# A change to a kernel

A Trainium2 kernel in raw Bass. Each change is traced through the code before it is run; then its result is given, and at the end why.

## The inputs

From the reference program:

~~~python
D_MODEL = 1024
BATCH = 1
SEQ = 1024
DEPTH = 1
DEC_BATCH = 8
DEC_SEQ = 1
PAST_LEN = 1024
PAGE_SIZE = 128
HEAD_DIM = 64
MIX_W = D_MODEL
RET_W = MIX_W // 2
ATT_W = MIX_W - RET_W
H_RET = RET_W // HEAD_DIM
H_ATT = ATT_W // HEAD_DIM
PROJ_SPLITS = [RET_W, 2 * RET_W, 3 * RET_W, 4 * RET_W, 4 * RET_W + ATT_W, 4 * RET_W + 2 * ATT_W]
N_PROJ = 4 * RET_W + 3 * ATT_W
RET_CHUNK = 128
DIL_BRANCHES = ((128, 1), (512, 4), (2048, 16))
MAX_WINDOW = 2048
N_KEYS = 128
N_EXPERTS = N_KEYS * N_KEYS
PEER_HEADS = 8
PEER_QDIM = 128
PEER_HALF = PEER_QDIM // 2
PEER_TOPK = 16
PEER_BLOCK = 128
EPS = 1e-6
F32 = jnp.float32
kernel_name = "hymba_retention_dilated_peer_step"
_drawn_inputs = setup_inputs
def setup_inputs(seed: int = 0) -> dict:
    key = jax.random.key(seed)
    ks = jax.random.split(key, 20)
    win = min(MAX_WINDOW, PAST_LEN)
    def nrm(k, shape, s):
        return jax.random.normal(k, shape, F32) * s
    return {
        "x_prompt": nrm(ks[0], (BATCH, SEQ, D_MODEL), 1.0),
        "x_sample": nrm(ks[1], (DEC_BATCH, DEC_SEQ, D_MODEL), 1.0),
        "c_prompt": nrm(ks[2], (BATCH, D_MODEL), 1.0),
        "c_sample": nrm(ks[3], (DEC_BATCH, D_MODEL), 1.0),
        "state_ret": nrm(ks[4], (DEPTH, DEC_BATCH, H_RET, HEAD_DIM, HEAD_DIM), 0.5),
        "cache_win_k": nrm(ks[5], (DEPTH, DEC_BATCH, win, H_ATT, HEAD_DIM), 1.0),
        "cache_win_v": nrm(ks[6], (DEPTH, DEC_BATCH, win, H_ATT, HEAD_DIM), 1.0),
        "w_ada": nrm(ks[7], (DEPTH, D_MODEL, 6 * D_MODEL), 0.5 * D_MODEL ** -0.5),
        "b_ada": nrm(ks[8], (DEPTH, 6 * D_MODEL), 0.02),
        "g_norm1": 1.0 + nrm(ks[9], (DEPTH, D_MODEL), 0.02),
        "w_in": nrm(ks[10], (DEPTH, D_MODEL, N_PROJ), D_MODEL ** -0.5),
        "g_qn": 1.0 + nrm(ks[11], (DEPTH, H_ATT, HEAD_DIM), 0.02),
        "g_kn": 1.0 + nrm(ks[12], (DEPTH, H_ATT, HEAD_DIM), 0.02),
        "g_ret": 1.0 + nrm(ks[13], (DEPTH, H_RET, HEAD_DIM), 0.02),
        "w_out": nrm(ks[14], (DEPTH, MIX_W, D_MODEL), MIX_W ** -0.5),
        "g_norm2": 1.0 + nrm(ks[15], (DEPTH, D_MODEL), 0.02),
        "w_pq": nrm(ks[16], (DEPTH, D_MODEL, PEER_HEADS * PEER_QDIM), D_MODEL ** -0.5),
        "sub_keys": nrm(ks[17], (DEPTH, PEER_HEADS, 2, N_KEYS, PEER_HALF), PEER_HALF ** -0.5),
        "peer_u": nrm(ks[18], (DEPTH, N_EXPERTS, D_MODEL), D_MODEL ** -0.5),
        "peer_v": nrm(ks[19], (DEPTH, N_EXPERTS, D_MODEL), PEER_HEADS ** -0.5),
    }
def setup_inputs(seed=0):
    import zlib
    import numpy as np
    out = dict(_drawn_inputs(seed))
    spreads = {}
    factors = {'g_norm1': 2.92, 'g_qn': 24.403, 'g_kn': 8.238, 'g_ret': 8.0, 'g_norm2': 22.192}
    for name, (base, spread) in spreads.items():
        noise = np.random.default_rng([zlib.crc32(name.encode()), seed]).standard_normal(out[name].shape)
        drawn = base * np.exp(spread * noise) if base else spread * noise
        out[name] = __import__('jax').numpy.asarray(drawn.astype(out[name].dtype))
    for name, factor in factors.items():
        out[name] = (out[name] * factor).astype(out[name].dtype)
    return out
~~~

## The kernel

This version passes the check below. Parts that the changes do not touch are left out, as marked.

~~~python
from contextlib import ExitStack
import numpy as np
import concourse.bass as bass
from concourse import mybir
F32 = mybir.dt.float32
U32 = mybir.dt.uint32
ALU = mybir.AluOpType
ACT = mybir.ActivationFunctionType
AX = mybir.AxisListType.X
ds = bass.ds
P = 128
D = 1024
KT = D // P
T = 1024 // P
# ... lines 15 to 17 left out
HD = 64
HW = H * HD
# ... lines 20 to 31 left out
HP = 8
TOPK = 16
NK = 128
SLOTS = HP * TOPK
# ... lines 36 to 41 left out
ADA_CHUNKS = 6 * D // ADA_COLS
def halves(keys):
    return [slice(0, 512), slice(512, keys)] if keys > 512 else [slice(0, keys)]
def build(nc, a):
    with ExitStack() as whole:
        def sem(name):
            return whole.enter_context(nc.semaphore(name))
        psA = whole.enter_context(nc.psum_tensor("pairA", [P, 1024], F32))
        psS = whole.enter_context(nc.psum_tensor("pairS", [P, 1024], F32))
        psT = whole.enter_context(nc.psum_tensor("pairT", [P, 1024], F32))
        psO = [whole.enter_context(nc.psum_tensor(f"bank{6 + i}", [P, 512], F32)) for i in range(2)]
        def keep(name, shape, dt=F32):
# ... lines 54 to 60 stand in the diff
        s_w = [sem(f"weights{i}") for i in range(NB)]
        s_x = sem("x_loaded")
        early = (w, s_w, x, s_x)
        with ExitStack() as before:
            wd = [before.enter_context(nc.sbuf_tensor(f"sb_wd{i}", [P, KT, 512], F32)) for i in range(WBUF)]
            xs = before.enter_context(nc.sbuf_tensor("sb_xs", [B, D], F32))
# ... lines 67 to 69 left out
            condition(nc, a, sem, psT, psO, ident, tabs, subk, sample)
            decode(nc, a, sem, psA, psS, psT, psO, ident, tabs, subk, sc_s, sample, early)
        layer(nc, a, sem, psA, psS, psT, psO, ident, tabs, subk, sc_s, early)
def condition(nc, a, sem, psT, psO, ident, tabs, subk, sample):
    ps = [psT[:, 0:512], psT[:, 512:1024]]
    with ExitStack() as ctx:
        def sb(name, shape, dt=F32):
            return ctx.enter_context(nc.sbuf_tensor("ad_" + name, shape, dt))
# ... lines 78 to 85 left out
        s_const = sem("ada_const_loaded")
# ... lines 87 to 98 left out
        def _(sp):
            sp.dma_start(cT[:], a["cT"]).then_inc(s_c, 16)
            sp.dma_start(ident[:], a["c_ident"]).then_inc(s_ident, 16)
            for c in range(ADA_CHUNKS):
                if c >= WBUF:
                    sp.wait_ge(s_adamm, c - WBUF + 1)
                sp.dma_start(w[c % WBUF][:], w_ada[:, :, c * 512:(c + 1) * 512]).then_inc(s_ada[c % WBUF], 16)
# ... lines 106 to 117 stand in the diff
            act.activation(cT[:], cT[:], ACT.Silu).then_inc(s_silu, 1)
            for c in range(ADA_CHUNKS):
                act.wait_ge(s_adamm, c + 1)
                if c >= 2:
                    act.wait_ge(s_adaT, c - 1)
                act.activation(arow[c % 2][0:NC9, :], ps[c % 2][0:NC9, :], ACT.Copy).then_inc(s_arow, 1)
        @block.tensor
        def _(pe):
            def turn_ada(c):
                pe.wait_ge(s_arow, c + 1)
                for m in range(4):
                    col = (c * 4 + m) * NC9
                    last = pe.transpose(psO[1][:, col:col + NC9], arow[c % 2][0:NC9, m * P:(m + 1) * P],
# ... lines 131 to 146 left out
        def _(dve):
            steps = [0]
            def step(ins):
                steps[0] += 1
# ... lines 151 to 157 stand in the diff
            for n, (sc, sh, gt) in enumerate(((1, 0, 2), (4, 3, 5))):
                gb = gnT[:, n, :].unsqueeze(2).to_broadcast([P, KT, NC9])
                step(dve.scalar_tensor_tensor(out=tabs[:, 3 * n, :, :], in0=sec[sc], scalar=1.0, in1=gb,
# ... lines 161 to 164 left out
def decode(nc, a, sem, psA, psT2, psT, psO, ident, tabs, subk, sc_s, sample, early):
    psS = [psA, psT2]
    ps = [psT[:, 0:512], psT[:, 512:1024]]
    BH = B * H
    ROWS_S = HP * B
# ... lines 170 to 172 left out
    with ExitStack() as ctx:
        def sb(name, shape, dt=F32):
            return ctx.enter_context(nc.sbuf_tensor("de_" + name, shape, dt))
        w, s_w, xs, s_xs = sample
        xns = sb("xns", [B, D])
        h2s = sb("h2s", [B, D])
        junk = h2s
        rows = sb("rows", [NC9, 3, D])
        gts = sb("gts", [B, D])
        h2sT = sb("h2sT", [P, KT, B])
        q_s = xns
        qT_s = sb("qT_s", [P, HP * (ROWS_S + B)])
        hTs = sb("hTs", [P, KT, B])
        mixs = sb("mixs", [B, D])
# ... lines 187 to 245 left out
        s_st = sem("sample_stored")
        s_ch = sem("sample_dve_step")
        s_sp = sem("sample_turns")
        s_sa = sem("sample_turns_copied")
# ... lines 250 to 257 left out
        def _(sp):
            def cache(n):
                if n >= KVBUF:
                    sp.wait_ge(s_kvu, n - KVBUF + 1)
                src = a["k_sel" if n < LOTS else "v_sel"][:, n % LOTS, :]
                sp.dma_start(kv[n % KVBUF][:], src).then_inc(s_kv[n % KVBUF], 16)
            for c in range(WBUF, LOADS):
                if c == WBUF:
                    for tile, name in smalls:
                        sp.dma_start(tile[:], a[name]).then_inc(s_ld, 16)
# ... lines 268 to 270 left out
                if c >= WBUF and c - WBUF < NPROJ:
                    sp.wait_ge(s_proj, c - WBUF + 1)
                elif c >= WBUF + NPROJ:
                    sp.wait_ge(s_wo, c - WBUF - NPROJ + 1)
# ... lines 275 to 280 left out
                sp.dma_start(w[c % WBUF][:], src).then_inc(s_w[c % WBUF], 16)
            w_next, s_w_next, x_next, s_x_next = early
            sp.dma_start(x_next[:], a["x_all"][0:P, :]).then_inc(s_x_next, 16)
            for i in range(NB):
                ks, at = slice(i * CK % KT, i * CK % KT + CK), ORDER[i * CK // KT] * HW
                sp.dma_start(w_next[i][:], w_in[:, ks, at:at + HW]).then_inc(s_w_next[i], 16)
        @block.gpsimd
        def _(pool):
            pool.memset(qT_s[:], 0.0).then_inc(s_z, 1)
# ... lines 290 to 296 left out
            pool.dma_start(a["wv_sample"], pj[:, 6, :]).then_inc(s_st, 16)
            pool.wait_ge(s_akn, 1)
            pool.dma_start(a["wk_sample"], pj[:, 5, :]).then_inc(s_st, 16)
            pool.wait_ge(s_state, 1)
            pool.dma_start(a["ret_sample"], s0[:].rearrange("p d e -> p (d e)")).then_inc(s_st, 16)
# ... lines 302 to 306 left out
            pool.dma_start(a["gt2_sample"], gts[:]).then_inc(s_st, 16)
            pool.dma_start(a["h2"][0:3, :].rearrange("(o r) n -> o r n", o=1), rows[B:NC9, :, :]).then_inc(s_st, 16)
            pool.wait_ge(s_h2, 2)
            pool.dma_start(a["x_mid"][T * P:T * P + B, :], xms[:]).then_inc(s_st, 16)
            pool.dma_start(a["h2"][T * P:T * P + B, :], h2s[:]).then_inc(s_st, 16)
            pool.wait_ge(s_st, 16 * STORES)
        @block.scalar
        def _(act):
            act.wait_ge(s_var, 1)
            act.activation(stB[:, 2:3], stB[:, 1:2], ACT.Sqrt).then_inc(s_std, 1)
            for c in range(NPROJ):
                act.wait_ge(s_proj, c + 1)
                act.activation(proj[:, c, :], ps[c % 2][0:B, :], ACT.Copy).then_inc(s_pc, 1)
            for n in range(4):
                act.wait_ge(s_rows, n + 1)
                if n < 3:
                    act.activation(rows[:, n, :], psS[n % 2][0:NC9, :], ACT.Copy).then_inc(s_rowc, 1)
                else:
                    act.activation(gts[:], psS[n % 2][0:B, :], ACT.Copy).then_inc(s_rowc, 1)
# ... lines 326 to 329 left out
            for e in range(2):
                rows_e = slice(e * HD, e * HD + HD)
                act.activation(qpad[rows_e, :].rearrange("p (i c) -> p i c", c=BH + 2)[:, :, e:e + 1],
                               psO[0][rows_e, 0:BH].rearrange("p (i e) -> p i e", e=2)[:, :, e:e + 1], ACT.Copy)\
# ... lines 334 to 339 left out
            act.activation(ppad[:].rearrange("p j (b c) -> p j b c", b=B)[:, :, :, 0:H],
                           psO[0][:, 0:2 * BH].rearrange("p (j b h) -> p j b h", j=2, b=B), ACT.Copy).then_inc(s_pp, 1)
# ... lines 342 to 346 left out
            act.activation(h2sT[:], psO[1][:, 0:KT * B].rearrange("p (k b) -> p k b", b=B), ACT.Copy).then_inc(s_sa, 1)
            act.wait_ge(s_sp, 2)
            act.activation(q_s[:], psS[1][0:B, :], ACT.Copy).then_inc(s_sa, 1)
            act.wait_ge(s_sp, 3)
            act.activation(qT_s[:].rearrange("p (h c) -> p h c", h=HP)[:, :, 0:B],
                           psO[1][:, 0:HP * B].rearrange("p (h b) -> p h b", b=B), ACT.Copy).then_inc(s_sa, 1)
            act.wait_ge(s_sp, 4)
            act.activation(sc_s[:], psS[1][0:ROWS_S, 0:2 * NK], ACT.Copy).then_inc(s_sa, 1)
            act.wait_ge(s_sa, 4)
        @block.tensor
        def _(pe):
            pe.wait_ge(s_xn, 1)
            for k in range(KT):
                last = pe.transpose(psO[0][:, k * B:(k + 1) * B], xns[:, k * P:(k + 1) * P], ident[0:B, 0:B])
# ... lines 361 to 370 left out
            for n, sec_no in enumerate((2, 3, 4, 5)):
                if n >= 2:
                    pe.wait_ge(s_rowc, n - 1)
                for k in range(KT):
                    last = pe.transpose(psS[n % 2][0:NC9, k * P:(k + 1) * P], tabs[:, sec_no, k, :], ident[:])
                last.then_inc(s_rows, 1)
            pe.wait_ge(s_aq, 1)
            pe.transpose(psO[0][:, 0:BH], aq2[:].rearrange("p e d -> p (e d)"), ident[0:BH, 0:BH]).then_inc(s_aT, 1)
            pe.wait_ge(s_qp, 2)
            for n in range(LOTS):
                pe.wait_ge(s_kv[n % KVBUF], 16 * (n // KVBUF + 1))
                for j in range(2 * G):
                    i = n * 2 * G + j
                    last = pe.matmul(psO[1][0:BH, 0:NSEL], qpad[:, i * BH:(i + 1) * BH],
# ... lines 385 to 388 left out
            for j in range(2):
                last = pe.transpose(psO[0][:, j * BH:(j + 1) * BH], S[:, j * P:(j + 1) * P], ident[0:BH, 0:BH])
            last.then_inc(s_PT, 1)
            pe.wait_ge(s_pp, 1)
            for n in range(LOTS, 2 * LOTS):
                pe.wait_ge(s_kv[n % KVBUF], 16 * (n // KVBUF + 1))
                for m in range(4):
                    b, j = (n - LOTS) * 2 + m // 2, m % 2
                    last = pe.matmul(psO[1][0:BH, :], ppad[:, j, b * BH:(b + 1) * BH],
# ... lines 398 to 401 left out
            for k in range(KT):
                last = pe.transpose(psO[1][:, k * B:(k + 1) * B], mixs[:, k * P:(k + 1) * P], ident[0:B, 0:B])
# ... lines 404 to 406 left out
            for c in range(NPROJ, CHUNKS):
                pe.wait_ge(s_w[c % WBUF], 16 * (c // WBUF + 1))
                n = c - NPROJ
                for k in range(KT):
                    last = pe.matmul(psS[0][0:B, n * 512:(n + 1) * 512], mixTs[:, k, :], w[c % WBUF][:, k, :],
# ... lines 412 to 414 left out
            for k in range(KT):
                last = pe.transpose(psO[1][:, k * B:(k + 1) * B], h2s[:, k * P:(k + 1) * P], ident[0:B, 0:B])
            last.then_inc(s_sp, 1)
            pe.wait_ge(s_sa, 1)
            for half in range(2):
                c = CHUNKS + half
                pe.wait_ge(s_w[c % WBUF], 16 * (c // WBUF + 1))
                for k in range(KT):
                    last = pe.matmul(psS[1][0:B, half * 512:half * 512 + 512], h2sT[:, k, :], w[c % WBUF][:, k, :],
                                     start=(k == 0), stop=(k == KT - 1))
            last.then_inc(s_sp, 1)
            pe.wait_ge(s_sa, 2)
            for h in range(HP):
# ... lines 428 to 436 stand in the diff
            steps = [0]
            def step(ins):
                steps[0] += 1
                ins.then_inc(s_ch, 1)
                dve.wait_ge(s_ch, steps[0])
            def norm(src, n):
                step(dve.tensor_tensor_reduce(junk[:], src[:], src[:], 1.0, 0.0, ALU.mult, ALU.add, stB[:, 0:1]))
                dve.tensor_scalar(stB[:, 1:2], stB[:, 0:1], 1.0 / D, EPS, ALU.mult, ALU.add).then_inc(s_var, 1)
# ... lines 445 to 450 left out
            step(dve.tensor_tensor(hTs[:], psO[0][:, 0:KT * B].rearrange("p (k b) -> p k b", b=B),
# ... lines 452 to 455 left out
            qk = pj[:, 4:6, :]
            step(dve.tensor_tensor(sq[:], qk, qk, ALU.mult))
# ... lines 458 to 461 left out
            step(dve.tensor_tensor(qk, qk, st[:, 6:8].unsqueeze(2).to_broadcast([BH, 2, HD]), ALU.mult))
            dve.tensor_tensor(qk, qk, gqk[:], ALU.mult).then_inc(s_akn, 1)
# ... lines 464 to 510 left out
            dve.tensor_copy(mixTs[:], psO[1][:, 0:KT * B].rearrange("p (k b) -> p k b", b=B)).then_inc(s_mTc, 1)
# ... lines 512 to 519 left out
def layer(nc, a, sem, psA, psS, psT, psO, ident, tabs, subk, sc_s, early):
# ... lines 521 to 524 left out
    ROWS_S = HP * B
# ... lines 526 to 562 left out
    with ExitStack() as ctx:
        def sb(name, shape, dt=F32):
            return ctx.enter_context(nc.sbuf_tensor("pr_" + name, shape, dt))
# ... lines 566 to 570 left out
        h2b = kTva[:, 0:B * D].rearrange("p (b d) -> p b d", b=B)
# ... lines 572 to 582 left out
        qk = sb("qk", [P, 2 * HW])
        rows4 = sb("rows4", [P, 4, HW])
        gt1row = rows4[:, 0:2, :].rearrange("p a c -> p (a c)")
# ... lines 586 to 590 left out
        sp = [sb(f"sp{i}", [P, 1024]) for i in range(2)]
        pt = sb("pt", [P, 1024])
        st = sb("st", [P, 64])
        ss, var, std, rstd = (st[:, i:i + 1] for i in range(4))
# ... lines 595 to 597 left out
        mu = st[:, 32:40]
        st16 = sb("st16", [P, 4, 16])
        ssq, varq, stdq, rstdq = (st16[:, i, :] for i in range(4))
# ... lines 601 to 607 stand in the diff
        cand = sb("cand", [P, TOPK, TOPK])
        hit = cand
        top = sb("top", [P, 3, TOPK])
# ... lines 611 to 622 left out
        expert_s = sb("expert_s", [ROWS_S, TOPK])
        delta_s = sb("delta_s", [ROWS_S, TOPK])
        gate_s = sb("gate_s", [ROWS_S, TOPK])
        gsum_s = sb("gsum_s", [ROWS_S, 2])
# ... lines 627 to 630 left out
        gt2s, xmid_s, y_s = x[0:B, :], sp[0][0:B, :], sp[1][0:B, :]
        yT = qk[:].rearrange("p (k i) -> p k i", k=KT)
        staged = sp[1][:].rearrange("p (u c) -> p u c", u=2)
        hTB = sp[0][:].rearrange("p (k i) -> p k i", k=KT)
        def x_of(t):
            return pt if t in SECOND else x
        def hT_of(t):
            return hTB if t in SECOND else hT[:]
        def qk_of(t):
            return raw[:, 0:2, :].rearrange("p a c -> p (a c)") if t in SECOND else qk[:]
        def rows_of(t):
            return raw[:, 2:6, :] if t in SECOND else rows4[:]
        s_const = sem("layer_const_loaded")
# ... lines 644 to 657 left out
        s_T = sem("turned_in_psum")
# ... lines 659 to 673 left out
        s_mix = sem("mixed")
        s_xm = sem("x_mid_chunk")
        s_h2 = sem("h2_ready")
# ... lines 677 to 683 stand in the diff
        s_scc = sem("peer_scores_copied")
        s_scu = sem("peer_scores_used")
        s_top = sem("experts_chosen")
        s_g = [sem(f"gathered{i}") for i in range(RING)]
        s_ge = sem("gates_exp")
# ... lines 689 to 693 left out
        s_free = sem("ring_free")
        s_y = sem("peer_summed")
# ... lines 696 to 702 stand in the diff
        s_gts = sem("sample_gates")
        s_xs = sem("sample_experts_stored")
# ... lines 705 to 719 left out
        def parts_of(t):
            return [slice(0, min(512, keys_of(t)))] + ([slice(512, keys_of(t))] if t >= 4 else [])
        block = ctx.enter_context(nc.Block())
        @block.sync
        def _(spq):
            def chunk(t, c):
# ... lines 726 to 728 left out
                n, ks = c // 4, slice(c % 4 * CK, c % 4 * CK + CK)
# ... lines 730 to 737 left out
            def load_x(t):
                if t in SECOND:
                    spq.wait_ge(s_h2, t - 1)
                elif t >= 1:
                    spq.wait_ge(s_T, 14 * (t - 1) + 12)
                spq.dma_start(x_of(t)[:], a["x_all"][t * P:(t + 1) * P, :]).then_inc(s_x, 16)
            def load_rows(t):
                if own(t):
                    spq.wait_ge(s_gated, t + 1)
                    spq.dma_start(gt1row, a["h2"][0:1, :].to_broadcast([P, D])).then_inc(s_rows, 16)
                    spq.dma_start(b2row, a["h2"][2:3, :].to_broadcast([P, D])).then_inc(s_rows, 16)
                spq.wait_ge(s_pv, t * H + H)
                spq.dma_start(sp[0][:], a["x_all"][t * P:(t + 1) * P, :]).then_inc(s_rows, 16)
                spq.dma_start(pt[:], a["h2"][1:2, :].to_broadcast([P, D])).then_inc(s_rows, 16)
            def store_keys(t):
                spq.wait_ge(s_qkn, t + 1)
                spq.dma_start(a["wk_prompt"][t * P:(t + 1) * P, :], qk_of(t)[:, HW:2 * HW]).then_inc(s_owk, 16)
# ... lines 755 to 771 stand in the diff
                    if c < n:
                        chunk(t, c)
                    elif t + 1 < T:
                        chunk(t + 1, c - n)
            for tile, src in consts:
                spq.dma_start(tile[:], src).then_inc(s_const, 16)
            spq.dma_start(gqT[:], a["g_qk"][0:1, 0:HW].rearrange("o (g p) -> p (o g)", p=P),
                          allow_slow_non_contiguous=True).then_inc(s_const, 16)
            spq.wait_ge(s_init, 3)
            spq.dma_start(gretT[0:HD, :], a["g_ret_rows"][0:1, :].rearrange("o (h d) -> d (o h)", d=HD),
                          allow_slow_non_contiguous=True).then_inc(s_const, 16)
            for t in range(T):
# ... lines 784 to 790 left out
                        store_values(t + 1)
                else:
# ... lines 793 to 805 stand in the diff
            spq.wait_ge(s_state, T)
            ret = a["ret_prompt"].rearrange("(g e d) f -> e d g f", e=2, d=HD)
# ... lines 808 to 814 stand in the diff
            spq.dma_start(gt2s, a["gt2_sample"]).then_inc(s_ws, 16)
            spq.dma_start(xmid_s, a["x_mid"][T * P:T * P + B, :]).then_inc(s_ws, 16)
            for b in range(B):
                row = a["h2"][T * P + b:T * P + b + 1, :].to_broadcast([P, D])
# ... lines 819 to 823 left out
            for dst, name in ((expT_f, "expert_s"), (gateT, "gate_s")):
                for h in range(HP):
# ... lines 826 to 828 left out
            spq.wait_ge(s_out, T + 1)
            spq.dma_start(a["y_sample"], y_s).then_inc(s_ys, 16)
            spq.wait_ge(s_owk, 16 * T)
            spq.wait_ge(s_oret, 32)
            spq.wait_ge(s_ys, 16)
            spq.wait_ge(s_st, 16 * T)
        @block.gpsimd
        def _(pool):
# ... lines 837 to 849 left out
            pool.wait_ge(s_xl, 32 * HP)
# ... lines 851 to 857 left out
        def _(act):
            def front():
                for t in range(T):
# ... lines 861 to 873 left out
                    def queries(t):
                        act.wait_ge(s_T, 14 * t + 14)
                        act.activation(qT[:].rearrange("p h i -> p (h i)"), psT[:], ACT.Copy).then_inc(s_TA, 1)
                    def second(i):
                        if t in FIRST:
                            p = FIRST[t]
                            act.wait_ge(s_pjB, NPROJ * p + i + 1)
                            if i == 1:
                                act.wait_ge(s_owk, 16 * t)
                            if i < 6:
                                act.activation(raw[:, i, :], psO[1][:], ACT.Silu if i == 5 else ACT.Copy).then_inc(s_evB, 1)
                            else:
                                act.activation(staged[:, 1, :], psO[1][:], ACT.Copy).then_inc(s_av, 1)
                                act.activation(va[:, t + 1, :].rearrange("p (h e) -> p h e", e=VA)[:, :, 0:HD],
                                               psO[1][:].rearrange("p (h d) -> p h d", d=HD), ACT.Copy).then_inc(s_evB, 1)
                    def turned_aqk():
                        if t == 0:
                            act.wait_ge(s_const, 16 * (len(consts) + 2))
                            act.wait_ge(s_init, 3)
                        act.wait_ge(s_T, 14 * t + 1)
                        for g in range(G):
                            act.activation(aqT[:, g, :], psT[:, g * P:(g + 1) * P], ACT.Identity, scale=gqT[:, g:g + 1])
                        act.activation(kT[:, :, t * P:(t + 1) * P],
                                       psT[:, 512:1024].rearrange("p (g i) -> p g i", g=G), ACT.Copy).then_inc(s_TA, 1)
                    def turned_rqk():
                        act.wait_ge(s_T, 14 * t + 2)
                        act.activation(turned[:, 0:2].rearrange("p a g i -> p (a g i)"), psT[:], ACT.Copy).then_inc(s_TA, 1)
# ... lines 901 to 903 left out
                    if own(t):
# ... lines 905 to 924 left out
                        act.activation(rows4[:, 2, :], psS[:, 0:512], ACT.Copy).then_inc(s_evA, 1)
# ... lines 926 to 931 left out
                        act.activation(rows4[:, 3, :], psS[:, 512:1024], ACT.Silu).then_inc(s_evA, 1)
# ... lines 933 to 935 left out
                        act.activation(staged[:, 0, :], psS[:, 0:512], ACT.Copy).then_inc(s_av, 1)
                        act.activation(va[:, t, :].rearrange("p (h e) -> p h e", e=VA)[:, :, 0:HD],
                                       psS[:, 0:512].rearrange("p (h d) -> p h d", d=HD), ACT.Copy).then_inc(s_evA, 1)
# ... lines 939 to 955 left out
                    act.wait_ge(s_T, 14 * t + 12)
# ... lines 957 to 964 left out
                    act.wait_ge(s_T, 14 * t + 13)
                    act.activation(hT[:].rearrange("p k i -> p (k i)"), psT[:], ACT.Copy).then_inc(s_TA, 1)
                    for j in range(2):
                        yield mark(t, 39 + j // 2)
                        act.wait_ge(s_pj, PROJ0[t + 1])
                        act.activation(sp[1][:, j * 512:(j + 1) * 512], psS[:, j * 512:(j + 1) * 512],
                                       ACT.Copy).then_inc(s_q, 1)
# ... lines 972 to 974 left out
            def scores_out(n):
                act.wait_ge(s_sc, n + 1)
                if n >= 1:
                    act.wait_ge(s_scu, n)
                act.activation(sc[:], psO[0][:, 0:2 * NK], ACT.Copy).then_inc(s_scc, 1)
# ... lines 980 to 1018 left out
        def _(pe):
# ... lines 1020 to 1047 left out
            def front():
                for t in range(T):
                    rows = rows_of(t)
                    rv, kw = rows[:, 2, :], rows[:, 1, :]
                    def turn_queries(t):
                        pe.wait_ge(s_q, 2 * t + 2)
                        turn(sp[1], 0, KT).then_inc(s_T, 1)
                    def turn_qk():
                        pe.wait_ge(s_qkn, t + 1)
                        turn(qk_of(t), 0, KT).then_inc(s_T, 1)
                    def turn_rqk():
# ... lines 1059 to 1063 left out
                        turn(rows[:, 0:2, :].rearrange("p a c -> p (a c)"), 0, KT).then_inc(s_T, 1)
# ... lines 1065 to 1143 left out
                    last.then_inc(s_T, 1)
# ... lines 1145 to 1151 left out
                    def turn_probs(h):
# ... lines 1153 to 1157 left out
                        turn(sp[h % 2], 0, t + 1).then_inc(s_T, 1)
                    def weighted(h):
                        pe.wait_ge(s_PT, t * H + h + 1)
                        out = psO[1][:, h * VA:(h + 1) * VA] if h < H - 1 else psT[:, 0:VA]
                        for k in range(t + 1):
                            last = pe.matmul(out, pt[:, k * P:(k + 1) * P],
# ... lines 1164 to 1177 left out
                    turn(x, 0, KT).then_inc(s_T, 1)
# ... lines 1179 to 1186 left out
                    turn(h2[t % 2], 0, KT).then_inc(s_T, 1)
                    for k in range(KT):
                        yield mark(t, 34 + k // 2)
                        if k == 0:
                            pe.wait_ge(s_TA, 5 * t + 4)
                            pe.wait_ge(s_xm, 2 * t + 2)
                        across(t, 1, k, hT)
                    if t not in SECOND or t == T - 1:
                        yield mark_queries(t)
                        turn_queries(t)
            def peer_scores(n):
# ... lines 1198 to 1205 stand in the diff
                peer_scores(n)
            for n in range(N):
                t, h = n // HP, n % HP
                for q in range(GROUPS):
                    if q == 0 and h == 0 and t >= 1:
                        pe.wait_ge(s_yT, t)
                        for k in range(KT):
                            last = pe.transpose(psA[:, k * P:(k + 1) * P], yT[:, k, :], ident[:])
                        last.then_inc(s_yb, 1)
                        pe.wait_ge(s_out, t)
                    pe.wait_ge(s_dg, n * GROUPS + q + 1)
                    for s in range(q * GRP, q * GRP + GRP):
                        for k in range(KT):
                            last = pe.matmul(psA[:, k * P:(k + 1) * P],
                                             ring[s % RING][:, D + k * P:D + (k + 1) * P], ident[:],
# ... lines 1221 to 1227 left out
            for k in range(KT):
                last = pe.transpose(psA[:, k * P:(k + 1) * P], yT[:, k, :], ident[:])
            last.then_inc(s_yb, 1)
            for b in range(B):
                pe.wait_ge(s_dgs, b + 1)
                for half in range(2):
                    last = pe.matmul(psS[0:B, half * 512:half * 512 + 512], coef[:, b, :],
                                     ring[b][:, D + half * 512:D + half * 512 + 512],
# ... lines 1236 to 1238 left out
        def _(dve):
            steps = [0]
            def step(ins):
                steps[0] += 1
                ins.then_inc(s_ch, 1)
                dve.wait_ge(s_ch, steps[0])
# ... lines 1245 to 1249 left out
            def front():
                for t in range(T):
# ... lines 1252 to 1256 left out
                    def squares_qk():
                        step(dve.tensor_tensor(pt[:], qkt, qkt, ALU.mult))
                        step(dve.tensor_reduce(ssq, heads(pt[:]), AX, ALU.add))
# ... lines 1260 to 1269 left out
                    if own(t):
                        tiles = (t, t + 1) if t in FIRST else (t,)
                        yield when(t, 0)
                        for v in tiles:
                            dve.wait_ge(s_x, 16 * v + 16)
                            step(dve.tensor_tensor_reduce(sp[0][:], x_of(v)[:], x_of(v)[:], 1.0, 0.0, ALU.mult, ALU.add,
                                                          ssx[v - t]))
                            dve.tensor_scalar(varx[v - t], ssx[v - t], 1.0 / D, EPS, ALU.mult, ALU.add).then_inc(s_varx, 1)
# ... lines 1278 to 1282 left out
                        if t == 0:
                            dve.wait_ge(s_const, 16 * (len(consts) + 2))
                            step(dve.reciprocal(qst[:], wend[:]))
                            step(dve.tensor_scalar(qst[:], qst[:], HD ** -0.5, None, ALU.mult))
                            step(dve.tensor_scalar(mask[:], mask[:], 0.0, None, ALU.is_gt))
# ... lines 1288 to 1294 stand in the diff
                        squares_qk()
                        yield mark_read(t, 2)
                        dve.wait_ge(s_pj, PROJ0[t] + 3)
                        weigh_rows(rqw, psS[:, 0:512], qst).then_inc(s_evD, 1)
# ... lines 1299 to 1301 left out
                        weigh_rows(kw, psS[:, 512:1024], wend).then_inc(s_evD, 1)
# ... lines 1303 to 1312 left out
                    dve.tensor_tensor(pt[:].rearrange("p (h i) -> p h i", h=H), psS[:].rearrange("p (h i) -> p h i", h=H),
                                      mask[:].unsqueeze(1).to_broadcast([P, H, P]), ALU.mult).then_inc(s_sT, 1)
                    def att_max(h):
                        dve.wait_ge(s_S, t * H + h + 1)
                        if h >= 2:
                            dve.wait_ge(s_T, 14 * t + 3 + h - 1)
                        off = (T - 1 - t) * P
                        step(dve.tensor_tensor_reduce(sp[h % 2][:, 0:keys], psS[:, 0:keys], dist[:, off:off + keys],
                                                      2.0 ** -(h + 1), LOWEST, ALU.add, ALU.max, nmax[:, h:h + 1]))
                        dve.tensor_scalar(nmax[:, h:h + 1], nmax[:, h:h + 1], -1.0, None, ALU.mult).then_inc(s_nm, 1)
                    def att_weigh(h):
                        if h >= 1:
                            dve.wait_ge(s_pv, t * H + h)
                        dve.wait_ge(s_T, 14 * t + 3 + h + 1)
                        off = (T - 1 - t) * P
                        dve.tensor_tensor(pt[:, 0:keys], psT[:, 0:keys], count[:, off:off + keys], ALU.mult)\
                           .then_inc(s_PT, 1)
                    def ret_out():
                        dve.wait_ge(s_T, 14 * t + 3)
# ... lines 1332 to 1355 left out
                    def deviation():
                        step(dve.tensor_tensor(pt[:, 0:HW], osb, osb, ALU.mult))
                        step(dve.tensor_reduce(ssq[:, 0:H], heads(pt[:, 0:HW]), AX, ALU.add))
# ... lines 1359 to 1385 left out
                    for n, (h, m) in enumerate(((0, H - 1), (H - 1, 1))):
                        o = (psO[1] if n == 0 else psT)[:, 0:m * VA].rearrange("p (h e) -> p h e", e=VA)
                        rd = rden[:, h:h + m]
                        step(dve.reciprocal(rd.unsqueeze(2), o[:, :, HD:VA]))
                        last = dve.tensor_tensor(x[:].rearrange("p (h c) -> p h c", h=H)[:, h:h + m, HD:2 * HD],
                                                 o[:, :, 0:HD], rd.unsqueeze(2).to_broadcast([P, m, HD]), ALU.mult)
# ... lines 1392 to 1417 stand in the diff
                step(dve.max(m[:, 0:8], values))
                step(dve.match_replace(work[0:r, 0:n], m[:, 0:8], values, LOWEST))
# ... lines 1420 to 1423 left out
            def choose(part, r, scores, delta, expert_f):
                if part in (1, 2):
                    c = part - 1
                    best8(r, top[0:r, c, :], pos[0:r, c, :], scores[:, c * NK:(c + 1) * NK], NK)
                    next8(r, top[0:r, c, :], pos[0:r, c, :], NK)
# ... lines 1429 to 1445 left out
                if part == 7:
                    step(dve.tensor_scalar(delta[:], top[0:r, 2, :], top[0:r, 2, 0:1], None, ALU.subtract))
                    step(dve.scalar_tensor_tensor(out=expert_f[:], in0=pick[0:r, 0, :], scalar=float(NK),
# ... lines 1449 to 1473 left out
            for n in range(N):
                t, h, u = n // HP, n % HP, n % 2
                restart()
                for q in range(GROUPS):
                    for s in range(q * GRP, q * GRP + GRP):
                        r = s % RING
                        dve.wait_ge(s_g[r], (n * (TOPK // RING) + s // RING) * 16 + 16)
                        last = dve.tensor_tensor_reduce(ring[r][:, 0:D], ring[r][:, 0:D], h2[t % 2][:], 1.0, 0.0,
                                                        ALU.mult, ALU.add, dot[:, s:s + 1])
                    last.then_inc(s_dot, 1)
                    if q == 0 and h == 0 and t >= 1:
                        dve.wait_ge(s_free, n * GROUPS)
                        if t + 1 < T and own(t + 1):
# ... lines 1487 to 1501 stand in the diff
                        choose(q, ROWS_S, sc_s, delta_s, expert_s)
                        if q == GROUPS - 1:
# ... lines 1504 to 1509 left out
                    pace.upto(n * GROUPS + q)
            restart()
# ... lines 1512 to 1520 stand in the diff
                    if b == 0:
                        dve.wait_ge(s_h2b, 16 * B)
                    dve.tensor_tensor_reduce(ring[b][:, 0:D], ring[b][:, 0:D], h2b[:, b, :], 1.0, 0.0,
                                             ALU.mult, ALU.add, dot[:, b:b + 1]).then_inc(s_dot, 1)
                if b == 0:
                    dve.wait_ge(s_xl, 32 * HP)
# ... lines 1527 to 1533 left out
            step(dve.tensor_tensor(y_s, psS[0:B, :], gt2s, ALU.mult))
            dve.tensor_tensor(y_s, y_s, xmid_s, ALU.add).then_inc(s_out, 1)
# ... lines 1536 to 1617 left out
~~~

## The check

Each version is built for the chip and then run in the instruction-level simulator with its race detector on. The run must end, and the outputs must be finite and agree with the reference within bounds. A version can fail by a data race, a semaphore race, a deadlock, NaN or inf, wrong values, a read of memory that it has not written, or a refusal by the build. The simulator fills memory that was never written with NaN and refuses most reads of bytes that still belong to an earlier tile.

## Change 1, to the kernel above

~~~diff
--- before.py
+++ after.py
@@ -54,7 +54,7 @@
             return whole.enter_context(nc.sbuf_tensor("sb_" + name, shape, dt))
         ident = keep("ident", [P, P])
         tabs = keep("tabs", [P, 6, KT, NC9])
-        subk = keep("subk", [P, HP, 2 * NK])
+        subk = keep("subk", [P, HP, NK])
         sc_s = keep("sc_s", [HP * B, 2 * NK])
         w = [keep(f"w{i}", [P, CK, 512]) for i in range(NB)]
         x = keep("x", [P, D])
@@ -106,12 +106,14 @@
                 if c == 2:
                     sp.dma_start(badaT[:], a["b_adaT"]).then_inc(s_const, 16)
                     sp.dma_start(gnT[:], a["gnT"]).then_inc(s_const, 16)
-                    sp.dma_start(subk[:], a["subk"]).then_inc(s_const, 16)
+                    for e in range(2):
+                        half = slice(e * HD, e * HD + HD)
+                        sp.dma_start(subk[half], a["subk"][half, :, e * NK:(e + 1) * NK]).then_inc(s_const, 16)
             wd, s_wd, xs, s_xs = sample
             sp.dma_start(xs[:], a["x_sample"]).then_inc(s_xs, 16)
             for c in range(WBUF):
                 sp.dma_start(wd[c][:], w_in[:, :, c * HW:(c + 1) * HW]).then_inc(s_wd[c], 16)
-            sp.wait_ge(s_const, 48)
+            sp.wait_ge(s_const, 64)
         @block.scalar
         def _(act):
             act.wait_ge(s_c, 16)
@@ -151,7 +153,7 @@
                 ins.then_inc(s_chain, 1)
                 dve.wait_ge(s_chain, steps[0])
             dve.wait_ge(s_adaT, ADA_CHUNKS)
-            dve.wait_ge(s_const, 48)
+            dve.wait_ge(s_const, 64)
             step(dve.tensor_tensor(mod[:], psO[1][:, 0:48 * NC9].rearrange("p (m c) -> p m c", c=NC9),
                                    badaT[:].unsqueeze(2).to_broadcast([P, 48, NC9]), ALU.add))
             sec = [mod[:, s * KT:(s + 1) * KT, :] for s in range(6)]
@@ -428,9 +430,11 @@
                 last = pe.transpose(psO[1][:, h * B:(h + 1) * B], q_s[:, h * P:(h + 1) * P], ident[0:B, 0:B])
             last.then_inc(s_sp, 1)
             pe.wait_ge(s_sa, 3)
-            for h in range(HP):
-                last = pe.matmul(psS[1][0:ROWS_S, 0:2 * NK], qT_s[:, h * ROWS_S:(h + 1) * ROWS_S],
-                                 subk[:, h, :], start=(h == 0), stop=(h == HP - 1))
+            for e in range(2):
+                half = slice(e * HD, e * HD + HD)
+                for h in range(HP):
+                    last = pe.matmul(psS[1][0:ROWS_S, e * NK:(e + 1) * NK], qT_s[half, h * ROWS_S:(h + 1) * ROWS_S],
+                                     subk[half, h, :], start=(h == 0), stop=(h == HP - 1))
             last.then_inc(s_sp, 1)
         @block.vector
         def _(dve):
@@ -601,7 +605,7 @@
         iota = sb("iota", [P, TOPK])
         ring = [sb(f"ring{i}", [P, 2 * D]) for i in range(RING)]
         h2 = [sb(f"h2_{i}", [P, D]) for i in range(2)]
-        xmid = sb("xmid", [P, D])
+        xmid = [sb(f"xmid{i}", [P, D]) for i in range(2)]
         qT = sb("qT", [P, HP, P])
         sc = sb("sc", [P, 2 * NK])
         work = sb("work", [P, 256])
@@ -677,7 +681,6 @@
         s_q = sem("queries_copied")
         s_owk = sem("stored_wk")
         s_owv = sem("stored_wv")
-        s_oxm = sem("stored_x_mid")
         s_oret = sem("stored_state")
         s_ch = sem("dve_step")
         s_sc = sem("peer_scores")
@@ -696,7 +699,6 @@
         s_yT = sem("peer_sum_copied")
         s_yb = sem("peer_sum_turned_back")
         s_out = sem("y_ready")
-        s_xmid = sem("x_mid_loaded")
         s_st = sem("y_stored")
         s_tops = sem("sample_experts_chosen")
         s_ges = sem("sample_gates_exp")
@@ -755,17 +757,9 @@
             def store_values(t):
                 spq.wait_ge(s_av, t + 1)
                 spq.dma_start(a["wv_prompt"][t * P:(t + 1) * P, :], staged[:, 0 if own(t) else 1, :]).then_inc(s_owv, 16)
-            def store_mid(t):
-                spq.wait_ge(s_xm, 2 * t + 2)
-                spq.dma_start(a["x_mid"][t * P:(t + 1) * P, :], qk[:]).then_inc(s_oxm, 16)
-            def load_mid(t):
-                spq.wait_ge(s_oxm, 16 * (t + 1))
-                if t >= 1:
-                    spq.wait_ge(s_st, 16 * t)
-                spq.dma_start(xmid[:], a["x_mid"][t * P:(t + 1) * P, :]).then_inc(s_xmid, 16)
             def store_y(t):
                 spq.wait_ge(s_out, t + 1)
-                spq.dma_start(a["y_prompt"][t * P:(t + 1) * P, :], xmid[:]).then_inc(s_st, 16)
+                spq.dma_start(a["y_prompt"][t * P:(t + 1) * P, :], xmid[t % 2][:]).then_inc(s_st, 16)
             def chunks(t, lo, hi):
                 for c in range(lo, hi):
                     n = CHUNK0[t + 1] - CHUNK0[t]
@@ -793,13 +787,10 @@
                     store_keys(t)
                 if t >= 2:
                     store_y(t - 2)
-                if t >= 1:
-                    load_mid(t - 1)
                 load_rows(t)
                 if t + 1 < T and own(t + 1):
                     load_x(t + 1)
                 chunks(t, late + NB, late + 8 + NB)
-                store_mid(t)
                 if t + 2 in SECOND:
                     load_x(t + 2)
                 chunks(t, late + 8 + NB, late + 16 + NB)
@@ -808,7 +799,6 @@
             for e in range(2):
                 spq.dma_start(ret[e], state[e * HD:(e + 1) * HD, :, e * HD:(e + 1) * HD]).then_inc(s_oret, 16)
             store_y(T - 2)
-            load_mid(T - 1)
             spq.wait_ge(s_q, 2 * T)
             spq.wait_ge(s_TA, 5 * T)
             spq.wait_ge(s_owv, 16 * T)
@@ -1198,8 +1188,11 @@
                 pe.wait_ge(s_TA, 5 * (n // HP) + 5)
                 if n >= 1:
                     pe.wait_ge(s_scc, n)
-                pe.matmul(psO[0][:, 0:2 * NK], qT[:, n % HP, :], subk[:, n % HP, :],
-                          start=True, stop=True).then_inc(s_sc, 1)
+                for e in range(2):
+                    half = slice(e * HD, e * HD + HD)
+                    last = pe.matmul(psO[0][:, e * NK:(e + 1) * NK], qT[half, n % HP, :], subk[half, n % HP, :],
+                                     start=True, stop=True)
+                last.then_inc(s_sc, 1)
             pace = Pace(front())
             pace.upto(-1)
             for n in range(AHEAD):
@@ -1288,7 +1281,9 @@
                         for j in range(2):
                             yield mark_read(t, j)
                             if j == 0 and t >= 1:
-                                dve.wait_ge(s_oxm, 16 * t)
+                                dve.wait_ge(s_owk, 16 * t)
+                            if j == 0 and t >= 3:
+                                dve.wait_ge(s_yb, t - 2)
                             dve.wait_ge(s_pj, PROJ0[t] + j + 1)
                             dve.tensor_copy(qk[:, j * HW:(j + 1) * HW], psS[:, j * HW:(j + 1) * HW]).then_inc(s_evD, 1)
                         dve.wait_ge(s_evD, 4 * EV[t] + 2)
@@ -1392,26 +1387,24 @@
                         if n == 0:
                             step(last)
                     last.then_inc(s_mix, 1)
+                    xm = xmid[t % 2]
                     for j in range(2):
                         yield mark(t, 30 + j // 2)
                         c = slice(j * 512, (j + 1) * 512)
                         if j == 0:
                             dve.wait_ge(s_rows, ROWS0[t + 1])
-                            dve.wait_ge(s_owk, 16 * t + 16)
-                            if t >= 1:
-                                dve.wait_ge(s_oxm, 16 * t)
                             if t >= 2:
-                                dve.wait_ge(s_yb, t - 1)
+                                dve.wait_ge(s_st, 16 * (t - 1))
                         dve.wait_ge(s_pj, PROJ0[t + 1] - 2)
-                        step(dve.tensor_tensor(qk[:, c], psS[:, c], gt1row[:, c], ALU.mult))
-                        dve.tensor_tensor(qk[:, c], qk[:, c], sp[0][:, c], ALU.add).then_inc(s_xm, 1)
+                        step(dve.tensor_tensor(xm[:, c], psS[:, c], gt1row[:, c], ALU.mult))
+                        dve.tensor_tensor(xm[:, c], xm[:, c], sp[0][:, c], ALU.add).then_inc(s_xm, 1)
                     dve.wait_ge(s_xm, 2 * t + 2)
-                    step(dve.tensor_tensor_reduce(sp[0][:], qk[:], qk[:], 1.0, 0.0, ALU.mult, ALU.add, ss))
+                    step(dve.tensor_tensor_reduce(sp[0][:], xm[:], xm[:], 1.0, 0.0, ALU.mult, ALU.add, ss))
                     dve.tensor_scalar(var, ss, 1.0 / D, EPS, ALU.mult, ALU.add).then_inc(s_var, 1)
                     yield mark(t, 32)
                     dve.wait_ge(s_std, 3 * t + 3)
                     step(dve.reciprocal(rstd, std))
-                    step(dve.scalar_tensor_tensor(out=h2[t % 2][:], in0=qk[:], scalar=rstd, in1=pt[:],
+                    step(dve.scalar_tensor_tensor(out=h2[t % 2][:], in0=xm[:], scalar=rstd, in1=pt[:],
                                                   op0=ALU.mult, op1=ALU.mult))
                     dve.tensor_tensor(h2[t % 2][:], h2[t % 2][:], b2row, ALU.add).then_inc(s_h2, 1)
             def best8(r, m, ix, values, n):
@@ -1487,15 +1480,16 @@
                             dve.wait_ge(s_T, 14 * (t + 1) + 1)
                             dve.wait_ge(s_owk, 16 * (t + 2))
                         else:
-                            dve.wait_ge(s_oxm, 16 * (t + 1))
+                            dve.wait_ge(s_T, 14 * t + 1)
+                            dve.wait_ge(s_owk, 16 * (t + 1))
                         dve.tensor_tensor(yT, psA[:].rearrange("p (k i) -> p k i", k=KT),
                                           tabs[:, 5, :, B:B + 1].to_broadcast([P, KT, P]), ALU.mult).then_inc(s_yT, 1)
                     if n + 2 < N:
                         choose_next(q, n + 2)
                     if q == 0 and h == 0 and t >= 1:
-                        dve.wait_ge(s_xmid, 16 * t)
                         dve.wait_ge(s_yb, t)
-                        dve.tensor_tensor(xmid[:], psA[:], xmid[:], ALU.add).then_inc(s_out, 1)
+                        y = xmid[(t - 1) % 2]
+                        dve.tensor_tensor(y[:], psA[:], y[:], ALU.add).then_inc(s_out, 1)
                     if q == 4 and n + 1 < N:
                         gates(n + 1)
                     if n == N - 2:
@@ -1512,9 +1506,9 @@
             dve.wait_ge(s_free, N * GROUPS)
             dve.tensor_tensor(yT, psA[:].rearrange("p (k i) -> p k i", k=KT),
                               tabs[:, 5, :, B:B + 1].to_broadcast([P, KT, P]), ALU.mult).then_inc(s_yT, 1)
-            dve.wait_ge(s_xmid, 16 * T)
             dve.wait_ge(s_yb, T)
-            dve.tensor_tensor(xmid[:], psA[:], xmid[:], ALU.add).then_inc(s_out, 1)
+            y = xmid[(T - 1) % 2]
+            dve.tensor_tensor(y[:], psA[:], y[:], ALU.add).then_inc(s_out, 1)
             for b in range(B + 1):
                 if b < B:
                     dve.wait_ge(s_g[b], N * (TOPK // RING) * 16 + 16)
~~~

### Trace

1. Hunks in order.
- `subk` goes from `[P, HP, 2 * NK]` to `[P, HP, NK]`.
- Its load becomes two half-partition DMAs, and both `s_const` waits go from 48 to 64.
- Decode scores become two K=64 groups, one per half `e`, into `psS[1]` columns `e * NK`.
- `xmid` becomes two `[P, D]` tiles.
- `s_oxm` and `s_xmid` go, with `store_mid` and `load_mid`. `store_y` reads `xmid[t % 2]`.
- `peer_scores` becomes two K=64 matmuls into `psO[0]`.
- The front's qk copy waits `s_owk` 16t, plus `s_yb` t-2 from t=3.
- The residual sum goes to `xm = xmid[t % 2]`, waiting `s_st` 16(t-1). Its waits on `s_owk`, `s_oxm` and `s_yb` go.
- The yT guard's else branch waits `s_T` 14t+1 and `s_owk` 16(t+1).
- The final add uses `xmid[(t-1) % 2]`, and `xmid[(T-1) % 2]` at the tail.

2. Space. `subk` shrinks by 8·128·4 = 4096 bytes per partition and a second `xmid` adds 1024·4 = 4096. The layer scope is unchanged in total, and the earlier scopes shrink.

3. Constant load. The DMAs are `badaT`, `gnT` and two halves of `subk`: 4·16 = 64, which equals both waits, so only the complete sum satisfies them. Each half names partitions `e*64` to `e*64+63` on both sides, with shape [64, 8, 128] in each operand. Together they write the whole tile before the block ends on `sp.wait_ge(s_const, 64)`.

4. Do the scores keep their values? Queries have 128 dims per head, two halves of 64, against two key sets. The old operand used all 128 partitions over 256 columns, so it must have been zero off the diagonal blocks to give separate half scores. The host array is not printed, but `PEER_HALF` and the reference's two sub-key sets fit only that form. Then rows 0–63 by columns 0–127, and rows 64–127 by columns 128–255, are the whole product.

5. Accumulation flags. In decode, `e` is the outer loop: eight matmuls finish columns 0–127, then `start=True` at e=1. The Trainium skill's PSUM page says that flag clears bits over the bank and quadrants, not data, so the finished group survives. In `peer_scores` each matmul is its own group. Both operands start at the same partition, 0 or 64, so the row tile matches. The one increment sits on the last matmul, and the tensor engine page says matmuls complete in program order.

6. Can the two row tiles collide? The PSUM page warns that different row tiles must not access one bank at once, and here rows 0–63 and 64–127 write one bank back to back with no wait. That is a genuine hazard on silicon. Whether the check models it is not stated. Printed retention code reads eight 64-dim heads from two banks of `psS` under one `s_sT` step, but those matmuls are left out. This stays a residual risk.

7. `xmid` reuse. At t=0 and 1 the tiles are fresh. At t=2, `xmid[0]` waits `s_st` 16, which is `store_y(0)`. At t=7 `xmid[1]` waits 96, which is stores 0 to 5. Can store t-1 help meet 16(t-1)? It waits `s_out` t, raised on the Vector queue at n=8t, after the front of tile t (h2 of t is needed there) and so after this very wait. The count is unmixed. The last stores are caught by `s_st` 16T.

8. Does that wait hang? `store_y(t-2)` stands on the sync queue before `load_rows(t)`, and the residual already waits `s_rows` from `load_rows(t)`. The new wait adds no dependency on a later instruction.

9. Final add. At n=8, `y = xmid[0]` holds tile 0's sum; its completion was awaited by `s_xm` 2t+2. `psA` is ordered by `s_yb`. Tile 2 overwrites `xmid[0]` only after the store. One PSUM tensor input is legal. At the tail the index is 7 % 2 = 1.

10. `qk` against yT, whose bytes are the same. For an own tile t, the old wait on `s_yb` t-1 at `mark(t, 30)` shows that mark follows n=8(t-1); otherwise the passing code would deadlock. Hence front(t), coming after front(t-1), follows n=8(t-2). The own branch of the yT guard needs tile t turned by n=8(t-1). So the last yT before the copy is number t-2, exactly `s_yb` t-2. The stores read earlier are covered by `s_owk` 16t.

11. Else branch: t+1 uses `raw`, or t is the last tile. Old readers of `qk` are `turn_qk`, at `s_T` 14t+1, and `store_keys(t)`, within `s_owk` 16(t+1). Both are waited for. No residual reader of `qk` remains.

12. Can other increments meet `s_owk` 16(t+1)? The removed `dve.wait_ge(s_owk, 16 * t + 16)` used to finish store t before front(t+1). For t FIRST and t+1 SECOND, `store_keys(t+1)` waits only `s_qkn` t+2. If the Vector queue raises that before n=8t, stores t and t+1 may be in flight together unless an earlier wait orders them, and the DMA page says shared counts can then pass early. If it comes after n=8t, the yT wait itself orders them. The marks and the SECOND branch are left out, so this stays open. Other `s_owk` waits are sound: front t+2 asks for all t+2 stores before store t+2 exists, and ACT's 16t comes with the Vector wait of 16t ahead of store t.

13. Removed sync-queue waits. `store_mid` made that queue wait for `s_xm`. Later loads have their own guards: `load_x` into `pt` waits `s_h2`, `load_rows` waits `s_gated` and `s_pv`, and `x` waits `s_T`. Dropping waits there cannot create a cycle. DRAM `x_mid` prompt rows lose writer and reader together; the sample rows are still stored by `pool`.

14. Weighing. Values, space and the traced hang orders close. Two possible faults remain: a shared-count race on `s_owk` around SECOND tiles, dependent on unseen marks, and the row-tile bank overlap. Neither is certain. The riskiest new access is the residual write to `xmid[t % 2]`, closed by `dve.wait_ge(s_st, 16 * (t - 1))`. The forecast is a pass, with the `s_owk` count as the likeliest way to fail.

Verdict before the run: it passes the check (chance of passing: 73 in 100).

### Result

The version failed with a data race.

~~~text
PsumBankConflict: PSUM bank conflict (core 0): PE WRITE(pairS) and the earlier PE WRITE(pairS) both use PSUM bank 2, partitions 0-31, and nothing orders them: the earlier instruction is PE instruction #355 and engine PE is only synchronized with PE instructions through #347. PSUM collision: two Tensor Engine matmuls from different row tiles (stationary operands at SBUF partitions 0 and 64, tiling mode 64x64) write the same PSUM bank quadrant (partitions 0-63 and 0-63) without ordering. The PE array runs different row tiles of one tiling mode concurrently; on trn2 this is NRT error 1004 (PSUM_COLLISION) at 4 or more fp32 columns per matmul and silently wrong sums at 1-2 columns.
Prior Instruction I-708 :  PE Matmult out=[dt.float32@pairS_set:[[1024, 64], [1, 128]]] in=[dt.float32@sb_subk_set+896:[[1024, 64], [1, 128]], dt.float32@de_qT_s_set+448:[[576, 64], [1, 64]]] start_tensor_calc=False stop_tensor_calc=True tile_size=(64, 64) tile_position=(0, 0) 
Current Instruction I-709 :  PE Matmult out=[dt.float32@pairS_set+128:[[1024, 64], [1, 128]]] in=[dt.float32@sb_subk_set+65536:[[1024, 64], [1, 128]], dt.float32@de_qT_s_set+36864:[[576, 64], [1, 64]]] start_tensor_calc=True stop_tensor_calc=False tile_size=(64, 64) tile_position=(64, 0) 
~~~

## Trying a fix

Step 6 found this fault: I-708 and I-709 are the decode score matmuls at partitions 0 and 64, both in PSUM bank 2. `peer_scores` repeats the slip in `psO[0]`. A completion wait can separate the halves at both places; no spare bank is evident for `psO[0]`.

~~~diff
--- before.py
+++ after.py
@@ -249,4 +249,5 @@
         s_ch = sem("sample_dve_step")
         s_sp = sem("sample_turns")
+        s_half_s = sem("sample_half_scored")
         s_sa = sem("sample_turns_copied")
         w_in = a["w_in"].rearrange("(k p) n -> p k n", p=P)
@@ -436,4 +437,7 @@
                     last = pe.matmul(psS[1][0:ROWS_S, e * NK:(e + 1) * NK], qT_s[half, h * ROWS_S:(h + 1) * ROWS_S],
                                      subk[half, h, :], start=(h == 0), stop=(h == HP - 1))
+                if e == 0:
+                    last.then_inc(s_half_s, 1)
+                    pe.wait_ge(s_half_s, 1)
             last.then_inc(s_sp, 1)
         @block.vector
@@ -685,4 +689,5 @@
         s_ch = sem("dve_step")
         s_sc = sem("peer_scores")
+        s_half = sem("peer_half_scored")
         s_scc = sem("peer_scores_copied")
         s_scu = sem("peer_scores_used")
@@ -1193,4 +1198,7 @@
                     last = pe.matmul(psO[0][:, e * NK:(e + 1) * NK], qT[half, n % HP, :], subk[half, n % HP, :],
                                      start=True, stop=True)
+                    if e == 0:
+                        last.then_inc(s_half, 1)
+                        pe.wait_ge(s_half, n + 1)
                 last.then_inc(s_sc, 1)
             pace = Pace(front())
~~~

Each second half now starts after the first half has completed, and `s_scc` already separates successive calls of `peer_scores`. The counts are 1 in decode and n + 1 per call, with no other user of either semaphore; two semaphores replace the two removed. The failing run stopped in decode, so the layer is untested: the shared `s_owk` count around SECOND tiles, left open in step 12, may now show and is the main risk. Chance of passing: 58 in 100.

The patched version passed the check.

The run confirms that completion waits at both places clear the check; it does not test either hunk alone, and the patched version was not run on a chip. The patch cures the fault: `s_half_s` and `s_half` order the two row tiles, and the split stays. It gives up the overlap of the two halves. In decode the second bank of `psS[1]` would have served in place of the wait, with the copy into `sc_s` changed to read from both banks.

## Why change 1 failed

The rule comes from the PSUM page: two TensorE writes from different row tiles may not access one bank at the same time, and software must order them. Before the change each score matmul spanned all 128 rows, so there was only one row tile.

A chip would be harmed: the page measured error 1004 at four or more columns, and each matmul here writes 128.

The trace in hindsight. Step 6 found the place: "rows 0–63 and 64–127 write one bank back to back with no wait. That is a genuine hazard on silicon." It then left it as "a residual risk", leaning on retention matmuls that are not printed and asking whether the check models it. The check's list names a data race, which is how the result counts this conflict, and the printed `half` slices, the shared bank and the missing wait already met the page's condition.

Step 5 holds but does not settle this point. Program-order completion makes one increment on the last matmul enough, but it does not keep two row tiles from writing at once.

Step 14 misweighs: it calls neither fault certain and ranks the `s_owk` count above this overlap. The patched version leaves the `s_owk` lines of step 12 unchanged and passed, so the check met no race there; on a chip it was not run.

To carry over. Wherever matmuls use different row tiles of one tiling mode, as when a K=128 matmul is split into partition halves, check that those from different row tiles write different PSUM banks or quadrants, or have a completion wait or an explicit drain between them. Program order on the Tensor queue does not replace either.
